# A change to a kernel

A Trainium2 kernel in Tile. Each change is traced through the code before it is run; then its result is given, and at the end why.

## The inputs

From the reference program:

~~~python
D_MODEL = 1024
BATCH = 1
SEQ = 512
DEPTH = 2
MIX_WIDTH = 2 * D_MODEL
SSD_WIDTH = D_MODEL
SSD_HEAD_DIM = 64
SSD_HEADS = SSD_WIDTH // SSD_HEAD_DIM
SSD_GROUPS = 4
SSD_STATE = 128
SSD_CHUNK = 128
CONV_WIDTH = 5
CONV_CH = SSD_WIDTH + 2 * SSD_GROUPS * SSD_STATE
S5_WIDTH = MIX_WIDTH - SSD_WIDTH
S5_GROUP_CH = 16
S5_GROUPS = S5_WIDTH // S5_GROUP_CH
S5_STATE = 64
D_FF = 4 * D_MODEL
IN_PROJ = SSD_WIDTH + CONV_CH + 2 * SSD_HEADS + S5_WIDTH
DEEPNORM_ALPHA = (2 * DEPTH) ** 0.25
DEEPNORM_BETA = (8 * DEPTH) ** -0.25
NORM_EPS = 1e-5
kernel_name = 'hybrid_ssd_s5_deepnorm_encoder'
_drawn_inputs = setup_inputs
def setup_inputs(seed: int = 0) -> dict:
    key = jax.random.key(seed)
    ks = jax.random.split(key, 32)
    f32 = jnp.float32
    nrm = lambda k, shape, s: jax.random.normal(k, shape, f32) * s
    L = DEPTH
    dt0 = jnp.exp(jax.random.uniform(ks[5], (L, 2, SSD_HEADS), f32, math.log(1e-3), math.log(1e-1)))
    n_idx = jnp.arange(S5_STATE, dtype=f32)
    return {
        'x': nrm(ks[0], (BATCH, SEQ, D_MODEL), 1.0),
        'ln_in_g': 1.0 + nrm(ks[1], (D_MODEL,), 0.02),
        'ln_in_b': nrm(ks[2], (D_MODEL,), 0.02),
        'w_in': nrm(ks[3], (L, D_MODEL, IN_PROJ), D_MODEL ** -0.5),
        'conv_w': nrm(ks[4], (L, CONV_WIDTH, CONV_CH), CONV_WIDTH ** -0.5),
        'conv_b': nrm(ks[6], (L, CONV_CH), 0.02),
        'dt_bias': dt0 + jnp.log(-jnp.expm1(-dt0)),
        'a_log': jnp.log(jax.random.uniform(ks[7], (L, 2, SSD_HEADS), f32, 1.0, 16.0)),
        'ssd_d': 1.0 + nrm(ks[8], (L, SSD_HEADS), 0.1),
        'ssd_norm_w': 1.0 + nrm(ks[9], (L, SSD_WIDTH), 0.02),
        's5_a_re': -0.5 + nrm(ks[10], (L, 2, S5_GROUPS, S5_STATE), 0.01),
        's5_a_im': jnp.pi * n_idx + nrm(ks[11], (L, 2, S5_GROUPS, S5_STATE), 0.01),
        's5_log_step': jax.random.uniform(ks[12], (L, 2, S5_GROUPS), f32, math.log(1e-3), math.log(1e-1)),
        's5_b_re': nrm(ks[13], (L, S5_GROUPS, S5_STATE, S5_GROUP_CH), (2 * S5_GROUP_CH) ** -0.5),
        's5_b_im': nrm(ks[14], (L, S5_GROUPS, S5_STATE, S5_GROUP_CH), (2 * S5_GROUP_CH) ** -0.5),
        's5_c_re': nrm(ks[15], (L, 2, S5_GROUPS, S5_GROUP_CH, S5_STATE), 0.5),
        's5_c_im': nrm(ks[16], (L, 2, S5_GROUPS, S5_GROUP_CH, S5_STATE), 0.5),
        's5_d': nrm(ks[17], (L, S5_WIDTH), 0.5),
        'w_glu': nrm(ks[18], (L, S5_WIDTH, S5_WIDTH), S5_WIDTH ** -0.5),
        'b_glu': nrm(ks[19], (L, S5_WIDTH), 0.02),
        's5_norm_w': 1.0 + nrm(ks[20], (L, S5_WIDTH), 0.02),
        'w_out': nrm(ks[21], (L, MIX_WIDTH, D_MODEL), MIX_WIDTH ** -0.5 * DEEPNORM_BETA),
        'ln1_g': 1.0 + nrm(ks[22], (L, D_MODEL), 0.02),
        'ln1_b': nrm(ks[23], (L, D_MODEL), 0.02),
        'w_mlp1': nrm(ks[24], (L, D_MODEL, D_FF), D_MODEL ** -0.5),
        'w_mlp2': nrm(ks[25], (L, D_FF, D_MODEL), D_FF ** -0.5 * DEEPNORM_BETA),
        'ln2_g': 1.0 + nrm(ks[26], (L, D_MODEL), 0.02),
        'ln2_b': nrm(ks[27], (L, D_MODEL), 0.02),
    }
def setup_inputs(seed=0):
    import zlib
    import numpy as np
    out = dict(_drawn_inputs(seed))
    spreads = {}
    factors = {'conv_b': 5.097,
     'ssd_d': 3.274,
     'ssd_norm_w': 7.838,
     's5_a_re': 8.0,
     'b_glu': 8.0,
     's5_norm_w': 8.0}
    for name, (base, spread) in spreads.items():
        noise = np.random.default_rng([zlib.crc32(name.encode()), seed]).standard_normal(out[name].shape)
        drawn = base * np.exp(spread * noise) if base else spread * noise
        out[name] = __import__('jax').numpy.asarray(drawn.astype(out[name].dtype))
    for name, factor in factors.items():
        out[name] = (out[name] * factor).astype(out[name].dtype)
    return out
~~~

## The kernel

This version passes the check below. Parts that the changes do not touch are left out, as marked.

~~~python
import math
from contextlib import ExitStack
import numpy as np
import concourse.bass as bass
import concourse.tile as tile
from concourse import mybir
from concourse._compat import with_exitstack
F32 = mybir.dt.float32
F32R = mybir.dt.float32r
I32 = mybir.dt.int32
AF = mybir.ActivationFunctionType
ALU = mybir.AluOpType
PSUM = mybir.MemoryType.PSUM if hasattr(mybir, "MemoryType") else bass.MemoryType.PSUM
DRAM = bass.MemoryType.DRAM
D = 1024
TC = dict(schedule_with_timeline_sim=True)
T = 512
L = 2
ALPHA = (2 * L) ** 0.25
EPS = 1e-5
LOG2E = 1.4426950408889634
MAGIC = 12582912.0
# ... lines 23 to 27 left out
CST = {"id": (0, 128), "U": (128, 256), "Lo": (256, 384), "mf": (384, 896), "mb": (896, 1408),
       "i16": (1408, 1424), "isf": (1424, 1425), "isb": (1425, 1426), "ones": (1426, 1554)}
NCST = 1554
SP = {"cw": (0, 80), "cb": (80, 96), "dtb": (96, 97), "alog": (97, 98), "D": (98, 106), "nw": (106, 114),
      "s5d": (114, 122), "bglu": (122, 130), "s5nw": (130, 138), "are": (138, 202), "aim": (202, 266),
      "lst": (266, 330)}
NSP = 330
@with_exitstack
def kernel_body(ctx: ExitStack, tc: tile.TileContext, A, out, depth=L, dbg=None):
    nc = tc.nc
    V, G, S, PE = nc.vector, nc.gpsimd, nc.scalar, nc.tensor
    dbg = dbg or {}
    def dump(name, ap):
        if name in dbg:
            nc.sync.dma_start(dbg[name], ap)
    per = ctx.enter_context(tc.tile_pool(name="per", bufs=1))
    wp = ctx.enter_context(tc.tile_pool(name="wp", bufs=3))
    ps = ctx.enter_context(tc.tile_pool(name="ps", bufs=1, space=bass.MemoryType.PSUM))
    dr = ctx.enter_context(tc.tile_pool(name="dr", bufs=1, space=DRAM))
    NB = {"mm": 3, "ss": 2, "s5": 3}
    def psum(tag, name, cols=512):
        return ps.tile([128, cols], F32, tag=tag, name=name, bufs=NB[tag], padded_shape=[128, 512])
    cst = per.tile([128, NCST], F32, tag="cst", name="cst")
    def C(n):
        a, b = CST[n]
        return cst[:, a:b]
    mhalf = per.tile([128, 4], F32, tag="mhalf", name="mhalf")
    G.memset(mhalf, -0.5)
    ident = C("id")
    def wunit(src, e=None):
        e = e or V
        raw = wp.tile([128, 1024], F32, tag="raw", name="raw", bufs=3)
        nc.sync.dma_start(raw, src)
        hi = wp.tile([128, 1024], F32R, tag="whi", name="whi")
        lo = wp.tile([128, 1024], F32R, tag="wlo", name="wlo")
        with tc.high_priority():
            S.activation(hi, raw, AF.Copy)
            e.tensor_tensor(lo, raw, hi.bitcast(F32), op=ALU.subtract)
        return hi, lo
    def mm3(o, sh, sl, mh, ml, first, last):
        PE.matmul(o, lhsT=sh, rhs=mh, start=first, stop=False)
        PE.matmul(o, lhsT=sh, rhs=ml, start=False, stop=False)
        PE.matmul(o, lhsT=sl, rhs=mh, start=False, stop=last)
    def new_hT():
        hi = per.tile([128, 8, T], F32R, tag="hThi", name="hThi")
        lo = per.tile([128, 8, T], F32R, tag="hTlo", name="hTlo")
        return hi, lo
    def proj_mms(o, w, act, t0, t1):
        for k in range(8):
            ks = slice(k * 128, (k + 1) * 128)
            mm3(o[:, t0:t1], w[0][:, ks], w[1][:, ks], act[k][0][:, t0:t1], act[k][1][:, t0:t1], k == 0, k == 7)
    def proj_tile(src, act, tag, name, e=None):
        w = wunit(src, e)
        o = psum(tag, name)
        proj_mms(o, w, act, 0, T)
        return o
    def proj_halves(srcs, act, tag, name):
        ws = [wunit(x) for x in srcs]
        os_ = [psum(tag, name) for _ in srcs]
        for hf in range(2):
            for w, o in zip(ws, os_):
                proj_mms(o, w, act, hf * 256, hf * 256 + 256)
        return os_
    def layer_norm(pool, h, t, gb, hT):
        x = h[t]
        st = pool.tile([128, 2, 6], F32, tag="st", name="st", bufs=2)
        for i in range(2):
            V.bn_stats(out=st[:, i], in_=x[:, i * 512:(i + 1) * 512])
        mv = pool.tile([128, 2], F32, tag="mv", name="mv", bufs=2)
        V.bn_aggr(out=mv, in_=st)
        ve = pool.tile([128, 1], F32, tag="ve", name="ve", bufs=2)
        V.tensor_scalar(ve, mv[:, 1:2], EPS, None, op0=ALU.add)
        rs = pool.tile([128, 1], F32, tag="rs", name="rs", bufs=2)
        G.tensor_tensor(rs, ve, mhalf[:, 0:1], op=ALU.pow)
        V.scalar_tensor_tensor(x, x, mv[:, 0:1], gb[:, 0], op0=ALU.subtract, op1=ALU.mult)
        V.scalar_tensor_tensor(x, x, rs, gb[:, 1], op0=ALU.mult, op1=ALU.add)
        if hT is None:
            return
        for q in range(2):
            p = psum("ss", "lnT")
            for k in range(4):
                kk = 4 * q + k
                PE.transpose(p[:, k * 128:(k + 1) * 128], x[:, kk * 128:(kk + 1) * 128], ident)
            pv = p.rearrange("p (k t) -> p k t", k=4)
            hi = hT[0][:, 4 * q:4 * q + 4, t * 128:(t + 1) * 128]
            lo = hT[1][:, 4 * q:4 * q + 4, t * 128:(t + 1) * 128]
            S.activation(hi, pv, AF.Copy)
            V.tensor_tensor(lo, pv, hi.bitcast(F32), op=ALU.subtract)
        S.activation(x, x, AF.Copy, scale=ALPHA)
    def load_gb(pool, i):
        gb = pool.tile([128, 2, D], F32, tag="gb", name="gb", bufs=1)
        nc.sync.dma_start(gb, A["ln"][i:i + 1].to_broadcast([128, 2, D]))
        return gb
    def acts(hT):
        return [(hT[0][:, k], hT[1][:, k]) for k in range(8)]
    def aexp(pool, e, o, x, n):
        def t(nm, dt=F32):
            return pool.tile([128, n], dt, tag="ae_" + nm, name="ae_" + nm, bufs=1)
# ... lines 126 to 135 left out
        V.scalar_tensor_tensor(o, q, 1.0, ii.bitcast(F32), op0=ALU.add, op1=ALU.mult)
    def params(l, pool):
        sp = per.tile([128, NSP], F32, tag="sp", name="sp", bufs=2)
        nc.sync.dma_start(sp, A["sp"][l])
        def P_(n, i=None):
            a, b = SP[n]
            return sp[:, a:b] if i is None else sp[:, a + i:a + i + 1]
        def t(nm, n=64):
            return pool.tile([128, n], F32, tag="pp_" + nm, name="pp_" + nm, bufs=1)
# ... lines 145 to 149 left out
        Acol = per.tile([128, 1], F32, tag="Acol", name="Acol", bufs=2)
# ... lines 151 to 153 left out
        V.tensor_tensor(x, P_("are"), step, op=ALU.mult)
# ... lines 155 to 167 left out
        pw = per.tile([128, 2, 2, 9, 32], F32, tag="pw", name="pw", bufs=1)
# ... lines 169 to 173 left out
        ta = pool.tile([128, 2, 4, 32], F32, tag="pp_ta", name="pp_ta", bufs=1)
        for m in (1, 2, 4):
            for dd in range(2):
# ... lines 177 to 179 left out
                orr, oi = pw[:, 0, dd, m + 1:2 * m + 1], pw[:, 1, dd, m + 1:2 * m + 1]
                t1, t2 = ta[:, 0, 0:m], ta[:, 1, 0:m]
                V.tensor_tensor(t1, ar, br, op=ALU.mult)
                V.tensor_tensor(t2, ai, bi, op=ALU.mult)
                V.tensor_tensor(orr, t1, t2, op=ALU.subtract)
                V.tensor_tensor(t1, ar, bi, op=ALU.mult)
                V.tensor_tensor(t2, ai, br, op=ALU.mult)
                V.tensor_tensor(oi, t1, t2, op=ALU.add)
        l8 = per.tile([128, 2, 2, 64], F32, tag="l8", name="l8", bufs=1)
        v4 = lambda a: a.rearrange("p (d q) -> p d q", d=2)
        for i in range(2):
            V.tensor_copy(v4(l8[:, 0, i]), pw[:, 0, :, 8])
        V.tensor_scalar(v4(l8[:, 1, 0]), pw[:, 1, :, 8], -1.0, None, op0=ALU.mult)
        V.tensor_copy(v4(l8[:, 1, 1]), pw[:, 1, :, 8])
        co = per.tile([128, 2, 64], F32, tag="co", name="co", bufs=1)
        den, nr, t1 = t("den"), t("nr"), t("t1")
        V.tensor_tensor(den, P_("are"), P_("are"), op=ALU.mult)
        V.tensor_tensor(t1, P_("aim"), P_("aim"), op=ALU.mult)
        V.tensor_tensor(den, den, t1, op=ALU.add)
        V.reciprocal(out=den, in_=den)
        V.tensor_scalar(v2(nr), pw[:, 0, :, 1], -1.0, None, op0=ALU.add)
        li = pw[:, 1, :, 1]
        V.tensor_tensor(co[:, 0], nr, P_("are"), op=ALU.mult)
# ... lines 203 to 205 left out
        V.tensor_tensor(v2(co[:, 1]), li, v2(P_("are")), op=ALU.mult)
# ... lines 207 to 209 left out
        pd = dr.tile([2, 2, 8, 32, 128], F32, tag="pd", name="pd", bufs=2)
        for ri in range(2):
# ... lines 212 to 217 left out
            rows = pool.tile([128, 4, 128], F32, tag="pp_rows", name="pp_rows", bufs=1)
# ... lines 219 to 223 left out
    def dt_prep(l, pool, hT, prm):
        wd = pool.tile([128, 8, 32], F32, tag="wd", name="wd", bufs=1)
# ... lines 226 to 234 left out
        def t(nm, n=128):
            return pool.tile([128, n], F32, tag="dt_" + nm, name="dt_" + nm, bufs=1)
# ... lines 237 to 239 left out
        S.activation(e, e, AF.Exp, scale=-1.0)
        V.tensor_scalar(z, e, 2.0, None, op0=ALU.add)
        V.reciprocal(out=z, in_=z)
        V.tensor_tensor(z, z, e, op=ALU.mult)
        V.tensor_tensor(z2, z, z, op=ALU.mult)
# ... lines 245 to 247 left out
        V.scalar_tensor_tensor(q, q, 1.0, z, op0=ALU.add, op1=ALU.mult)
        V.tensor_scalar(v, v, 0.0, None, op0=ALU.max)
        V.scalar_tensor_tensor(dt, q, 2.0, v, op0=ALU.mult, op1=ALU.add)
        a = z2
        V.tensor_scalar(a, dt, prm["A"], None, op0=ALU.mult)
# ... lines 253 to 266 left out
        V.tensor_tensor(dec, dec, dt, op=ALU.mult)
        ad = dr.tile([16, 2, 2, 4, 128], F32, tag="ad", name="ad", bufs=2)
# ... lines 269 to 275 left out
        V.tensor_scalar(tb, one, tot, None, op0=ALU.mult)
        PE.matmul(p[:, 256:384], lhsT=tb, rhs=ident, start=True, stop=True)
        fac = per.tile([128, 3, 4, 2, 16], F32, tag="fac", name="fac", bufs=1)
        S.activation(fac.rearrange("p a c d h -> p (a c d h)"), p[:, 0:384], AF.Copy)
        return dict(ad=ad, dtT=fac[:, 0], dec=fac[:, 1], tot=fac[:, 2])
    def s5_u(pool, o, Ud, m):
        us = per.tile([128, 8, 64], F32, tag="us", name="us", bufs=1)
        S.activation(us, o.rearrange("p (c j) -> p j c", j=8)[:, ::-1], AF.Copy)
        nc.scalar.dma_start(Ud[:, m].rearrange("j p c -> p j c"), us)
    def s5_loadU(pool, Ud, m0, n, bufs):
        U = pool.tile([128, 8 * n, 64], F32, tag="U", name="U", bufs=bufs)
        for j in range(8):
            nc.sync.dma_start(U[16 * j:16 * j + 16], Ud[j, m0:m0 + n].rearrange("m (g h) c -> h (m g) c", h=16))
        return U
    def s5_v(l, pool, prm, U, XV, m):
        B = pool.tile([128, 2, 512], F32, tag="Bv", name="Bv", bufs=1)
        nc.sync.dma_start(B.rearrange("p r c -> p (r c)"),
                          A["bb"][l, m].unsqueeze(0).to_broadcast([8, 16, 1024]))
        for dd in range(2):
            P = pool.tile([128, 2, 512], F32, tag="Pv", name="Pv", bufs=3)
# ... lines 296 to 298 left out
            W = pool.tile([128, 2, 512], F32, tag="Wv", name="Wv", bufs=2)
            t1 = pool.tile([128, 512], F32, tag="tv%d" % dd, name="tv", bufs=1)
# ... lines 301 to 304 left out
            if dd:
                t1 = pool.tile([128, 512], F32, tag="tv0", name="tv", bufs=1)
            V.tensor_tensor(W[:, 1], P[:, 0], B[:, 1], op=ALU.mult)
            V.tensor_tensor(t1, P[:, 1], B[:, 0], op=ALU.mult)
            V.tensor_tensor(W[:, 1], W[:, 1], t1, op=ALU.add)
            p = psum("s5", "v_ps")
            pv = p.rearrange("p (r q c) -> p r q c", r=2, q=4)
            for q in range(4):
                for ri in range(2):
                    for a in range(2):
                        g = 2 * q + a
                        u = U[:, 8 * (m % 4) + g]
                        if dd:
                            u = u[:, ::-1]
                        PE.matmul(pv[64 * a:64 * a + 64, ri, q], lhsT=W[:, ri, g * 64:(g + 1) * 64], rhs=u,
                                  start=True, stop=True, tile_position=(0, 64 * a))
            S.activation(XV[:, :, dd, 4 * m:4 * m + 4, 1:64], pv[:, :, :, 0:63], AF.Copy)
    def s5_scan(pool, prm, XV):
        l8 = prm["l8"]
        X = XV.rearrange("p r d q c -> p r (d q) c")
        for k in range(1, 63):
            t1 = pool.tile([128, 2, 64], F32, tag="sc1", name="sc1", bufs=1)
            t2 = pool.tile([128, 2, 64], F32, tag="sc2", name="sc2", bufs=1)
            V.tensor_tensor(t1, X[:, :, :, k], l8[:, 0], op=ALU.mult)
            V.tensor_tensor(t2, X[:, ::-1, :, k], l8[:, 1], op=ALU.mult)
            V.tensor_tensor(t1, t1, t2, op=ALU.add)
            V.tensor_tensor(X[:, :, :, k + 1], X[:, :, :, k + 1], t1, op=ALU.add)
    def s5_w(l, wy, pool, prm, KKd, m):
        P_, pw, co = prm["P"], prm["pw"], prm["co"]
        cb_ = wy.tile([128, 512], F32, tag="cb", name="cb", bufs=1)
        nc.sync.dma_start(cb_, A["cb"][l, m])
        cc = cb_[:, 0:256].rearrange("p (r d q h) -> p r d q h", r=2, d=2, q=4)
        bt = cb_[:, 256:512].rearrange("p (r q c) -> p r q c", r=2, q=4)
        cp = wy.tile([128, 2, 2, 4, 16], F32, tag="cp", name="cp", bufs=1)
        t1 = wy.tile([128, 2, 4, 16], F32, tag="tc1", name="tc1", bufs=1)
        t2 = wy.tile([128, 2, 4, 16], F32, tag="tc2", name="tc2", bufs=1)
        def cob(ri):
            return co[:, ri].rearrange("p (d q) -> p d q", d=2)[:, :, 4 * m:4 * m + 4].unsqueeze(3).to_broadcast(
                [128, 2, 4, 16])
        V.tensor_tensor(t1, cc[:, 0], cob(0), op=ALU.mult)
        V.tensor_tensor(t2, cc[:, 1], cob(1), op=ALU.mult)
        V.tensor_tensor(cp[:, 0], t1, t2, op=ALU.subtract)
        V.tensor_tensor(t1, cc[:, 0], cob(1), op=ALU.mult)
        V.tensor_tensor(t2, cc[:, 1], cob(0), op=ALU.mult)
        V.scalar_tensor_tensor(cp[:, 1], t1, -1.0, t2, op0=ALU.mult, op1=ALU.subtract)
        W = {}
        for dd in range(2):
            w = wy.tile([128, 2, 4, 8, 16], F32, tag="Wy", name="Wy", bufs=8)
            W[dd] = w
            def pb(ri):
                a = pw[:, ri, dd, 1:9, 4 * m:4 * m + 4].rearrange("p k q -> p q k")
                if dd:
                    a = a[:, :, ::-1]
                return a.unsqueeze(3).to_broadcast([128, 4, 8, 16])
            def cpb(i):
                return cp[:, i, dd].unsqueeze(2).to_broadcast([128, 4, 8, 16])
            t1 = wy.tile([128, 4, 8, 16], F32, tag="tw%d" % dd, name="tw", bufs=1)
            e = G if dd else V
            e.tensor_tensor(w[:, 0], cpb(0), pb(0), op=ALU.mult)
            e.tensor_tensor(t1, cpb(1), pb(1), op=ALU.mult)
            e.tensor_tensor(w[:, 0], w[:, 0], t1, op=ALU.add)
            e.tensor_tensor(w[:, 1], cpb(1), pb(0), op=ALU.mult)
            e.tensor_tensor(t1, cpb(0), pb(1), op=ALU.mult)
            e.tensor_tensor(w[:, 1], w[:, 1], t1, op=ALU.subtract)
        p = psum("s5", "kk_ps")
        for dd in range(2):
            for ri in range(2):
                for q in range(4):
                    PE.matmul(p[32 * q:32 * q + 32, 128 * dd:128 * dd + 128], lhsT=bt[:, ri, q],
                              rhs=W[dd][:, ri, q].rearrange("p i h -> p (i h)"),
                              start=(ri == 0), stop=(ri == 1), tile_position=(0, 32 * q))
        for dd in range(2):
            for ri in range(2):
                for q in range(4):
                    PE.matmul(p[32 * q:32 * q + 32, 256:272], lhsT=bt[:, ri, q], rhs=cp[:, ri, dd, q],
                              start=(dd == 0 and ri == 0), stop=(dd == 1 and ri == 1), tile_position=(0, 32 * q))
        kk = pool.tile([128, 240], F32, tag="kk", name="kk", bufs=2)
        V.scalar_tensor_tensor(kk[:, 112:128], C("i16"), P_("s5d", m), p[:, 256:272], op0=ALU.mult, op1=ALU.add)
        S.activation(kk[:, 0:112], p[:, 144:256], AF.Copy)
        S.activation(kk[:, 128:240], p[:, 0:112], AF.Copy)
        nc.scalar.dma_start(KKd[128 * m:128 * m + 128], kk)
        return W
    def s5_y(pool, Ud, XV, Gd, KKd, m, W):
        U = s5_loadU(pool, Ud, m, 2, 2)
        Gt = pool.tile([128, 16, 128], F32, tag="Gt", name="Gt", bufs=1)
        for j in range(8):
            nc.sync.dma_start(Gt[16 * j:16 * j + 16],
                              KKd[128 * m:128 * m + 256, 16 * j:16 * j + 128].rearrange("(g h) f -> h g f", h=16))
        gs = pool.tile([128, 8, 2, 64], F32, tag="gs", name="gs", bufs=2)
        for x in range(2):
            ya = psum("s5", "y_a")
            yb = psum("s5", "y_b")
            yv = [ya[:, 0:256].rearrange("p (q c) -> p q c", q=4), yb[:, 0:256].rearrange("p (q c) -> p q c", q=4)]
            for q in range(4):
                for a in range(2):
                    g = 8 * x + 2 * q + a
                    PE.matmul(yv[a][:, q], lhsT=Gt[:, g], rhs=U[:, g], start=True, stop=False)
                for dd in range(2):
                    for ri in range(2):
                        for a in range(2):
                            xs = XV[64 * a:64 * a + 64, ri, dd, 4 * (m + x) + q, 0:64]
                            if dd:
                                xs = xs[:, ::-1]
                            PE.matmul(yv[a][:, q],
                                      lhsT=W[m + x][dd][64 * a:64 * a + 64, ri, q].rearrange("p i h -> p (i h)"),
                                      rhs=xs, start=False, stop=(dd == 1 and ri == 1), tile_position=(64 * a, 0))
            for a in range(2):
                S.activation(gs[:, 4 * x:4 * x + 4, a], yv[a], AF.Gelu_apprx_tanh)
        for i in range(8):
            nc.scalar.dma_start(Gd[128 * m:128 * m + 256, i].rearrange("(g h) c -> h g c", h=16),
                                gs[16 * i:16 * i + 16].rearrange("p q a c -> p (q a) c"))
    def conv_tile(l, pool, act, prm, ti):
        P_ = prm["P"]
        o = proj_tile(A["wi"][l, ti], act, "mm", "xbc_ps", G)
        a = pool.tile([128, T], F32, tag="xbc", name="xbc", bufs=4)
        cw = P_("cw")
        wk = [cw[:, 5 * ti + k:5 * ti + k + 1] for k in range(5)]
        S.activation(a, o, AF.Identity, bias=P_("cb", ti), scale=wk[2])
        V.scalar_tensor_tensor(a[:, 1:], o[:, :T - 1], wk[1], a[:, 1:], op0=ALU.mult, op1=ALU.add)
        V.scalar_tensor_tensor(a[:, :T - 1], o[:, 1:], wk[3], a[:, :T - 1], op0=ALU.mult, op1=ALU.add)
        V.scalar_tensor_tensor(a[:, 2:], o[:, :T - 2], wk[0], a[:, 2:], op0=ALU.mult, op1=ALU.add)
        V.scalar_tensor_tensor(a[:, :T - 2], o[:, 2:], wk[4], a[:, :T - 2], op0=ALU.mult, op1=ALU.add)
        S.activation(a, a, AF.Silu)
        return a
    def to_rows(pool, src, tag, bufs):
        p = psum("s5", tag + "_ps")
        for c in range(4):
            PE.transpose(p[:, c * 128:(c + 1) * 128], src[:, c * 128:(c + 1) * 128], ident)
        o = pool.tile([128, 4, 128], F32, tag=tag, name=tag, bufs=bufs)
        S.activation(o, p.rearrange("p (c n) -> p c n", c=4), AF.Copy)
        return o
    def ssd_group(l, pool, act, prm, dtp, g, yd, ssq):
        P_ = prm["P"]
        BT = conv_tile(l, pool, act, prm, 8 + g)
        CT = conv_tile(l, pool, act, prm, 12 + g)
        B = to_rows(pool, BT, "Brow", 1)
        p = psum("s5", "cb_ps")
        for c in range(4):
            s = slice(c * 128, (c + 1) * 128)
            PE.matmul(p[:, s], lhsT=BT[:, s], rhs=CT[:, s], start=True, stop=True)
        CB = []
        for nm in ("U", "Lo"):
            t = pool.tile([128, 4, 128], F32, tag="CB" + nm, name="CB" + nm, bufs=1)
# ... lines 448 to 450 left out
        for j in range(2):
            ct = 2 * g + j
            xT = conv_tile(l, pool, act, prm, ct)
            X = to_rows(pool, xT, "Xrow", 1)
            St = []
            for dd in range(2):
                c0 = dd
                xd = pool.tile([128, 3, 2, 64], F32, tag="xd", name="xd", bufs=1)
# ... lines 459 to 461 left out
                sp_ = psum("s5", "st_ps")
                for i in range(3):
                    PE.matmul(sp_[:, i * 128:(i + 1) * 128], lhsT=B[:, c0 + i],
                              rhs=xd[:, i].rearrange("p h q -> p (h q)"), start=True, stop=True)
                s_ = pool.tile([128, 3, 128], F32, tag="S", name="S", bufs=3)
                order = [0, 1, 2] if dd == 0 else [2, 1, 0]
                S.activation(s_[:, order[0]], sp_[:, order[0] * 128:order[0] * 128 + 128], AF.Copy)
                for a_, b_ in ((order[0], order[1]), (order[1], order[2])):
                    for h in range(2):
                        V.scalar_tensor_tensor(
# ... lines 472 to 476 left out
            for h in range(2):
                hh = 2 * ct + h
                E = pool.tile([128, T], F32, tag="E", name="E", bufs=2)
                E2 = pool.tile([128, T], F32, tag="tmp", name="E2", bufs=3)
                abe = pool.tile([128, 2, 2, T], F32, tag="ab", name="ab", bufs=2)
# ... lines 482 to 488 left out
                w = pool.tile([128, 4, 128], F32, tag="w", name="w", bufs=1)
                w2 = pool.tile([128, 4, 128], F32, tag="tmp", name="w2", bufs=3)
# ... lines 491 to 509 left out
            V.scalar_tensor_tensor(y, xT, P_("D", ct), yp, op0=ALU.mult, op1=ALU.add)
            zp = proj_tile(A["wi"][l, 24 + ct], act, "mm", "z_ps", G)
            z = pool.tile([128, T], F32, tag="tmp", name="z", bufs=3)
# ... lines 513 to 520 left out
    def rms_col(ssq, name):
        p = psum("mm", "rms_ps", 4)
        for t in range(4):
            PE.matmul(p[:, t:t + 1], lhsT=ssq[:, t * 128:(t + 1) * 128], rhs=C("ones")[:, 0:1], start=True, stop=True)
        r = per.tile([128, 4], F32, tag="r_" + name, name="r_" + name, bufs=1)
        V.tensor_scalar(r, p[:, 0:4], 1.0 / D, EPS, op0=ALU.mult, op1=ALU.add)
        G.tensor_tensor(r, r, mhalf, op=ALU.pow)
        return r
    PT = ["mm", "mm", "mm", "ss"]
    def rows_proj(units, act, evac, last_done=None):
        for n in range(2):
            o = [psum(PT[t], "rp%d" % t) for t in range(4)]
# ... lines 533 to 544 left out
    def pool_(name, **kw):
        return tc.tile_pool(name=name, bufs=1, reuse_waits="tile", **kw)
    def h_tiles(pool):
        return [pool.tile([128, D], F32, tag="h%d" % t, name="h%d" % t, bufs=1) for t in range(4)]
    hd = dr.tile([4, 128, D], F32, tag="hd", name="hd", bufs=1)
    hT = new_hT()
    with pool_("ini") as pool:
# ... lines 552 to 556 left out
        for t in range(4):
            layer_norm(pool, h, t, gb, hT)
            nc.sync.dma_start(hd[t], h[t])
        prm = params(0, pool)
    for l in range(depth):
        act = acts(hT)
        P_ = prm["P"]
        Ud = dr.tile([8, 8, 128, 64], F32, tag="Ud", name="Ud", bufs=2)
        Gd = dr.tile([D, 8, 64], F32, tag="Gd", name="Gd", bufs=2)
        KKd = dr.tile([D, 240], F32, tag="KKd", name="KKd", bufs=2)
        yd = dr.tile([8, 128, T], F32, tag="yd", name="yd", bufs=2)
        with pool_("xv%d" % l) as xvp:
            XV = xvp.tile([128, 2, 2, 32, 64], F32, tag="XV", name="XV", bufs=1)
            G.memset(XV[:, :, :, :, 0:1], 0.0)
            ssq = per.tile([128, T], F32, tag="ssq", name="ssq", bufs=1)
            os_ = proj_halves([A["wi"][l, 16 + m] for m in range(3)], act, "mm", "u_ps")
            with pool_("dt%d" % l, side="right") as pool:
                dtp = dt_prep(l, pool, hT, prm)
            vgg = pool_("vg%d" % l, side="right")
            vg = vgg.__enter__()
            for m in range(8):
                o = os_[m] if m < 3 else proj_tile(A["wi"][l, 16 + m], act, "mm", "u_ps")
                s5_u(vg, o, Ud, m)
            for m in range(8):
                if m % 4 == 0:
                    U = s5_loadU(vg, Ud, m, 4, 1)
                s5_v(l, vg, prm, U, XV, m)
            s5_scan(per, prm, XV)
            with pool_("sd%d" % l) as pool:
                for g in range(4):
                    ssd_group(l, pool, act, prm, dtp, g, yd, ssq)
            vgg.__exit__(None, None, None)
            hpg = pool_("hp%d" % l, side="right")
            h = h_tiles(hpg.__enter__())
            for t in range(4):
                nc.sync.dma_start(h[t], hd[t])
            with pool_("sy%d" % l) as pool:
                W = {}
                for m in range(0, 10, 2):
                    for x in range(2):
                        if m < 8:
                            W[m + x] = s5_w(l, pool, pool, prm, KKd, m + x)
                    if m:
                        s5_y(pool, Ud, XV, Gd, KKd, m - 2, W)
                r1 = rms_col(ssq, "ssd")
                yT = new_hT()
                for k in range(8):
                    y = pool.tile([128, T], F32, tag="yl", name="yl", bufs=2)
                    nc.sync.dma_start(y, yd[k])
                    S.activation(yT[0][:, k], y, AF.Copy, scale=P_("nw", k))
                    V.scalar_tensor_tensor(yT[1][:, k], y, P_("nw", k), yT[0][:, k].bitcast(F32), op0=ALU.mult,
                                           op1=ALU.subtract)
                def ev_ssd(t, n, o):
                    hs = h[t][:, n * 512:(n + 1) * 512]
                    V.scalar_tensor_tensor(hs, o, r1[:, t:t + 1], hs, op0=ALU.mult, op1=ALU.add)
                rows_proj(A["wo"][l, 0], acts(yT), ev_ssd)
        with pool_("mo%d" % l) as pool:
            gT = []
            for k in range(8):
                gr = pool.tile([128, T], F32, tag="gr", name="gr", bufs=2)
                nc.sync.dma_start(gr, Gd[128 * k:128 * k + 128].rearrange("p i c -> p (i c)"))
                gh = pool.tile([128, T], F32R, tag="ahi", name="ahi", bufs=9)
                gl = pool.tile([128, T], F32R, tag="alo", name="alo", bufs=9)
                S.activation(gh, gr, AF.Copy)
                V.tensor_tensor(gl, gr, gh.bitcast(F32), op=ALU.subtract)
                gT.append((gh, gl))
            ssq = per.tile([128, T], F32, tag="ssq", name="ssq", bufs=1)
            vT = []
            for m in range(8):
                o = proj_tile(A["wg"][l, m], gT, "s5", "glu_ps")
                gr = pool.tile([128, T], F32, tag="gr", name="gr", bufs=2)
                nc.sync.dma_start(gr, Gd[128 * m:128 * m + 128].rearrange("p i c -> p (i c)"))
                sg = pool.tile([128, T], F32, tag="sg", name="sg", bufs=2)
                S.activation(sg, o, AF.Sigmoid, bias=P_("bglu", m))
                v = pool.tile([128, T], F32, tag="v", name="v", bufs=2)
                V.tensor_tensor(v.rearrange("p (c i) -> p i c", i=8), gr.rearrange("p (i c) -> p i c", i=8),
                                sg.rearrange("p (i c) -> p i c", i=8), op=ALU.mult)
                vh = pool.tile([128, T], F32R, tag="vhi", name="vhi", bufs=8)
                vl = pool.tile([128, T], F32R, tag="vlo", name="vlo", bufs=8)
                S.activation(vh, v, AF.Copy, scale=P_("s5nw", m))
                V.scalar_tensor_tensor(vl, v, P_("s5nw", m), vh.bitcast(F32), op0=ALU.mult, op1=ALU.subtract)
                S.activation(sg, v, AF.Square)
                if m == 0:
                    G.tensor_copy(ssq, sg)
# ... lines 641 to 646 left out
            def ev_s5(t, n, o):
                hs = h[t][:, n * 512:(n + 1) * 512]
                V.scalar_tensor_tensor(hs, o, r2[:, t:t + 1], hs, op0=ALU.mult, op1=ALU.add)
                if n == 1:
                    layer_norm(pool, h, t, gb, hT)
            rows_proj(A["wo"][l, 1], vT, ev_s5)
            act = acts(hT)
            gb = load_gb(pool, 2 + 2 * l)
            final = l == depth - 1
            hT = None if final else new_hT()
            def mlp_up(q):
                hid = []
                if q == 0:
                    os_ = proj_halves([A["w1"][l, m] for m in range(3)], act, "s5", "up_ps")
                for m in range(8):
                    o = os_[m] if q == 0 and m < 3 else proj_tile(A["w1"][l, 8 * q + m], act, "s5", "up_ps")
                    r = pool.tile([128, T], F32, tag="sg", name="hr", bufs=2)
                    S.activation(r, o, AF.Relu)
                    G.tensor_tensor(r, r, r, op=ALU.mult)
                    hh = pool.tile([128, T], F32R, tag="ahi", name="ahi", bufs=9)
                    hl = pool.tile([128, T], F32R, tag="alo", name="alo", bufs=9)
                    S.activation(hh, r, AF.Copy)
                    V.tensor_tensor(hl, r, hh.bitcast(F32), op=ALU.subtract)
                    hid.append((hh, hl))
                return hid
            for q in range(4):
                hid = mlp_up(q)
                def ev(t, n, o, q=q):
                    hs = h[t][:, n * 512:(n + 1) * 512]
                    V.tensor_tensor(hs, hs, o, op=ALU.add)
                    if q == 3 and n == 1:
                        layer_norm(pool, h, t, gb, hT)
                        if final:
                            nc.sync.dma_start(out[t * 128:(t + 1) * 128], h[t])
                        else:
                            nc.sync.dma_start(hd[t], h[t])
# ... lines 683 to 686 left out
def prepare(inp):
    f = lambda n: np.asarray(inp[n])
    o = {}
    o["x"] = f("x").reshape(T, D)
    def stat(w):
        l, k, n = w.shape
        return w.reshape(l, 8, 128, n // 128, 128).transpose(0, 3, 2, 1, 4).reshape(l, n // 128, 128, 1024)
    w = f("w_in")
    wx = stat(w[:, :, 1024:3072])
    wu = stat(w[:, :, 3104:])
    wz = stat(w[:, :, :1024])
    o["wi"] = np.concatenate([wx, wu, wz], axis=1)
    o["wd"] = w[:, :, 3072:3104].reshape(L, 8, 128, 32).transpose(0, 2, 1, 3)
    o["wg"] = stat(f("w_glu"))
    o["w1"] = stat(f("w_mlp1"))
    def mov(w):
        l, k, n = w.shape
        q = k // 1024
        return w.reshape(l, q, 4, 2, 128, 2, 512).transpose(0, 1, 5, 2, 4, 3, 6).reshape(l, q, 2, 4, 128, 1024)
    o["wo"] = mov(f("w_out"))
    o["w2"] = mov(f("w_mlp2"))
    o["ln"] = np.stack([np.stack([f("ln_in_g"), f("ln_in_b")])]
                       + [np.stack([f("ln%d_g" % i)[l], f("ln%d_b" % i)[l]]) for l in range(L) for i in (1, 2)])
    sp = np.zeros((L, 128, NSP), np.float32)
    def put(n, a):
        s, e = SP[n]
        sp[:, :, s:e] = a
    put("cw", f("conv_w").reshape(L, 5, 16, 128).transpose(0, 3, 2, 1).reshape(L, 128, 80))
    put("cb", f("conv_b").reshape(L, 16, 128).transpose(0, 2, 1))
    rows = lambda a: np.tile(a.reshape(L, 1, 32), (1, 4, 1)).reshape(L, 128, 1)
    put("dtb", rows(f("dt_bias")))
    put("alog", rows(f("a_log")))
    put("D", np.repeat(f("ssd_d"), 64, axis=1).reshape(L, 8, 128).transpose(0, 2, 1))
    col = lambda a: a.reshape(L, 8, 128).transpose(0, 2, 1)
    put("nw", col(f("ssd_norm_w")))
    put("s5d", col(f("s5_d")))
    put("bglu", col(f("b_glu")))
    put("s5nw", col(f("s5_norm_w")))
    ap = lambda a: a.reshape(L, 2, 32, 2, 64).transpose(0, 3, 4, 1, 2).reshape(L, 128, 64)
    put("are", ap(f("s5_a_re")))
    put("aim", ap(f("s5_a_im")))
    put("lst", ap(np.broadcast_to(f("s5_log_step")[..., None], (L, 2, 64, 64))))
    o["sp"] = sp
    cc = np.stack([f("s5_c_re"), f("s5_c_im")], 1)
    cc = cc.reshape(L, 2, 2, 8, 4, 2, 16, 64).transpose(0, 3, 5, 7, 1, 2, 4, 6).reshape(L, 8, 128, 256)
    bb = np.stack([f("s5_b_re"), f("s5_b_im")], 1)
    o["bb"] = bb.transpose(0, 4, 1, 2, 3).reshape(L, 16, 2, 8, 512).transpose(0, 3, 1, 2, 4).reshape(L, 8, 16, 1024)
# ... lines 734 to 741 left out
    def cput(n, a):
        i, j = CST[n]
        c[:, i:j] = a
# ... lines 745 to 747 left out
    cput("mf", np.tile(t > s, (1, 4)))
    cput("mb", np.tile(t < s, (1, 4)))
# ... lines 750 to 757 left out
def kernel(**inputs):
    import concourse.bacc as _bacc
    from concourse.bass_utils import run_bass_kernel_spmd as _run
    arrays = prepare(inputs)
    nc = _bacc.Bacc("TRN2", target_bir_lowering=False, num_devices=1)
    A = {n: nc.dram_tensor("in_" + n, a.shape, mybir.dt.from_np(a.dtype), kind="ExternalInput").ap()
         for n, a in arrays.items()}
    out = nc.dram_tensor("out_0_dram", (T, D), F32, kind="ExternalOutput").ap()
    with tile.TileContext(nc) as tc:
        kernel_body(tc, A, out)
    r = _run(nc, [{"in_" + n: a for n, a in arrays.items()}], core_ids=[0])
    return r.results[0]["out_0_dram"].reshape(1, T, D)
~~~

## The check

Each version is built for the chip and then run in the instruction-level simulator with its race detector on. The run must end, and the outputs must be finite and agree with the reference within bounds. A version can fail by a data race, a semaphore race, a deadlock, NaN or inf, wrong values, a read of memory that it has not written, or a refusal by the build. The simulator fills memory that was never written with NaN and refuses most reads of bytes that still belong to an earlier tile. Tile gives a tile its slot at its first write; tiles of one tag take their slots in the order in which the code first writes them, while other ready work may be reordered; a deadlock over slots is found when the kernel is built.

## Change 1, to the kernel above

~~~diff
--- before.py
+++ after.py
@@ -44,7 +44,7 @@
     wp = ctx.enter_context(tc.tile_pool(name="wp", bufs=3))
     ps = ctx.enter_context(tc.tile_pool(name="ps", bufs=1, space=bass.MemoryType.PSUM))
     dr = ctx.enter_context(tc.tile_pool(name="dr", bufs=1, space=DRAM))
-    NB = {"mm": 3, "ss": 2, "s5": 3}
+    NB = {"mm": 3, "ss": 1, "sm": 2, "s5": 2}
     def psum(tag, name, cols=512):
         return ps.tile([128, cols], F32, tag=tag, name=name, bufs=NB[tag], padded_shape=[128, 512])
     cst = per.tile([128, NCST], F32, tag="cst", name="cst")
@@ -104,7 +104,7 @@
         if hT is None:
             return
         for q in range(2):
-            p = psum("ss", "lnT")
+            p = psum("sm", "lnT")
             for k in range(4):
                 kk = 4 * q + k
                 PE.transpose(p[:, k * 128:(k + 1) * 128], x[:, kk * 128:(kk + 1) * 128], ident)
@@ -185,8 +185,8 @@
                 V.tensor_tensor(t1, ar, bi, op=ALU.mult)
                 V.tensor_tensor(t2, ai, br, op=ALU.mult)
                 V.tensor_tensor(oi, t1, t2, op=ALU.add)
-        l8 = per.tile([128, 2, 2, 64], F32, tag="l8", name="l8", bufs=1)
-        v4 = lambda a: a.rearrange("p (d q) -> p d q", d=2)
+        l8 = per.tile([128, 2, 2, 32, 2], F32, tag="l8", name="l8", bufs=1)
+        v4 = lambda a: a.rearrange("p q d -> p d q")
         for i in range(2):
             V.tensor_copy(v4(l8[:, 0, i]), pw[:, 0, :, 8])
         V.tensor_scalar(v4(l8[:, 1, 0]), pw[:, 1, :, 8], -1.0, None, op0=ALU.mult)
@@ -313,22 +313,21 @@
                 for ri in range(2):
                     for a in range(2):
                         g = 2 * q + a
-                        u = U[:, 8 * (m % 4) + g]
-                        if dd:
-                            u = u[:, ::-1]
-                        PE.matmul(pv[64 * a:64 * a + 64, ri, q], lhsT=W[:, ri, g * 64:(g + 1) * 64], rhs=u,
-                                  start=True, stop=True, tile_position=(0, 64 * a))
-            S.activation(XV[:, :, dd, 4 * m:4 * m + 4, 1:64], pv[:, :, :, 0:63], AF.Copy)
+                        PE.matmul(pv[64 * a:64 * a + 64, ri, q], lhsT=W[:, ri, g * 64:(g + 1) * 64],
+                                  rhs=U[:, 8 * (m % 4) + g], start=True, stop=True, tile_position=(0, 64 * a))
+            S.activation(XV[:, :, 4 * m:4 * m + 4, 64 * dd + 1 - dd:64 * dd + 64 - dd], pv[:, :, :, dd:63 + dd],
+                         AF.Copy)
     def s5_scan(pool, prm, XV):
         l8 = prm["l8"]
-        X = XV.rearrange("p r d q c -> p r (d q) c")
         for k in range(1, 63):
-            t1 = pool.tile([128, 2, 64], F32, tag="sc1", name="sc1", bufs=1)
-            t2 = pool.tile([128, 2, 64], F32, tag="sc2", name="sc2", bufs=1)
-            V.tensor_tensor(t1, X[:, :, :, k], l8[:, 0], op=ALU.mult)
-            V.tensor_tensor(t2, X[:, ::-1, :, k], l8[:, 1], op=ALU.mult)
+            t1 = pool.tile([128, 2, 32, 2], F32, tag="sc1", name="sc1", bufs=1)
+            t2 = pool.tile([128, 2, 32, 2], F32, tag="sc2", name="sc2", bufs=1)
+            x = XV[:, :, :, k:128 - k:127 - 2 * k]
+            x1 = XV[:, :, :, k + 1:127 - k:125 - 2 * k]
+            V.tensor_tensor(t1, x, l8[:, 0], op=ALU.mult)
+            V.tensor_tensor(t2, x[:, ::-1], l8[:, 1], op=ALU.mult)
             V.tensor_tensor(t1, t1, t2, op=ALU.add)
-            V.tensor_tensor(X[:, :, :, k + 1], X[:, :, :, k + 1], t1, op=ALU.add)
+            V.tensor_tensor(x1, x1, t1, op=ALU.add)
     def s5_w(l, wy, pool, prm, KKd, m):
         P_, pw, co = prm["P"], prm["pw"], prm["co"]
         cb_ = wy.tile([128, 512], F32, tag="cb", name="cb", bufs=1)
@@ -349,7 +348,7 @@
         V.scalar_tensor_tensor(cp[:, 1], t1, -1.0, t2, op0=ALU.mult, op1=ALU.subtract)
         W = {}
         for dd in range(2):
-            w = wy.tile([128, 2, 4, 8, 16], F32, tag="Wy", name="Wy", bufs=8)
+            w = wy.tile([128, 2, 4, 8, 16], F32, tag="Wy", name="Wy", bufs=6)
             W[dd] = w
             def pb(ri):
                 a = pw[:, ri, dd, 1:9, 4 * m:4 * m + 4].rearrange("p k q -> p q k")
@@ -384,35 +383,34 @@
         S.activation(kk[:, 128:240], p[:, 0:112], AF.Copy)
         nc.scalar.dma_start(KKd[128 * m:128 * m + 128], kk)
         return W
-    def s5_y(pool, Ud, XV, Gd, KKd, m, W):
-        U = s5_loadU(pool, Ud, m, 2, 2)
+    def s5_y(pool, Ud, XV, gF, KKd, m, W):
+        U = s5_loadU(pool, Ud, m, 2, 1)
         Gt = pool.tile([128, 16, 128], F32, tag="Gt", name="Gt", bufs=1)
         for j in range(8):
             nc.sync.dma_start(Gt[16 * j:16 * j + 16],
                               KKd[128 * m:128 * m + 256, 16 * j:16 * j + 128].rearrange("(g h) f -> h g f", h=16))
-        gs = pool.tile([128, 8, 2, 64], F32, tag="gs", name="gs", bufs=2)
+        gs = pool.tile([128, 8, 8, 16], F32, tag="gs", name="gs", bufs=1)
         for x in range(2):
-            ya = psum("s5", "y_a")
-            yb = psum("s5", "y_b")
-            yv = [ya[:, 0:256].rearrange("p (q c) -> p q c", q=4), yb[:, 0:256].rearrange("p (q c) -> p q c", q=4)]
+            y = psum("s5", "y5")
+            yv = y.rearrange("p (q f) -> p q f", q=4)
             for q in range(4):
                 for a in range(2):
                     g = 8 * x + 2 * q + a
-                    PE.matmul(yv[a][:, q], lhsT=Gt[:, g], rhs=U[:, g], start=True, stop=False)
+                    PE.matmul(yv[64 * a:64 * a + 64, q], lhsT=U[:, g], rhs=Gt[:, g], start=True, stop=False,
+                              tile_position=(0, 64 * a))
                 for dd in range(2):
                     for ri in range(2):
                         for a in range(2):
-                            xs = XV[64 * a:64 * a + 64, ri, dd, 4 * (m + x) + q, 0:64]
-                            if dd:
-                                xs = xs[:, ::-1]
-                            PE.matmul(yv[a][:, q],
-                                      lhsT=W[m + x][dd][64 * a:64 * a + 64, ri, q].rearrange("p i h -> p (i h)"),
-                                      rhs=xs, start=False, stop=(dd == 1 and ri == 1), tile_position=(64 * a, 0))
-            for a in range(2):
-                S.activation(gs[:, 4 * x:4 * x + 4, a], yv[a], AF.Gelu_apprx_tanh)
-        for i in range(8):
-            nc.scalar.dma_start(Gd[128 * m:128 * m + 256, i].rearrange("(g h) c -> h g c", h=16),
-                                gs[16 * i:16 * i + 16].rearrange("p q a c -> p (q a) c"))
+                            PE.matmul(yv[64 * a:64 * a + 64, q], lhsT=XV[64 * a:64 * a + 64, ri, 4 * (m + x) + q, 64 * dd:64 * dd + 64],
+                                      rhs=W[m + x][dd][64 * a:64 * a + 64, ri, q].rearrange("p i h -> p (i h)"),
+                                      start=False, stop=(dd == 1 and ri == 1), tile_position=(64 * a, 64 * a))
+            S.activation(gs[:, :, 4 * x:4 * x + 4].rearrange("p i q h -> p q i h"),
+                         y.rearrange("p (q i h) -> p q i h", q=4, i=8), AF.Gelu_apprx_tanh)
+        for ih in range(2):
+            p = psum("s5", "gT_ps")
+            for i in range(4):
+                PE.transpose(p[:, i * 128:(i + 1) * 128], gs[:, 4 * ih + i].rearrange("p q h -> p (q h)"), ident)
+            S.activation(gF[:, 4 * ih:4 * ih + 4], p.rearrange("p (i a c) -> p i a c", i=4, a=2), AF.Copy)
     def conv_tile(l, pool, act, prm, ti):
         P_ = prm["P"]
         o = proj_tile(A["wi"][l, ti], act, "mm", "xbc_ps", G)
@@ -427,7 +425,7 @@
         S.activation(a, a, AF.Silu)
         return a
     def to_rows(pool, src, tag, bufs):
-        p = psum("s5", tag + "_ps")
+        p = psum("sm", tag + "_ps")
         for c in range(4):
             PE.transpose(p[:, c * 128:(c + 1) * 128], src[:, c * 128:(c + 1) * 128], ident)
         o = pool.tile([128, 4, 128], F32, tag=tag, name=tag, bufs=bufs)
@@ -438,7 +436,7 @@
         BT = conv_tile(l, pool, act, prm, 8 + g)
         CT = conv_tile(l, pool, act, prm, 12 + g)
         B = to_rows(pool, BT, "Brow", 1)
-        p = psum("s5", "cb_ps")
+        p = psum("sm", "cb_ps")
         for c in range(4):
             s = slice(c * 128, (c + 1) * 128)
             PE.matmul(p[:, s], lhsT=BT[:, s], rhs=CT[:, s], start=True, stop=True)
@@ -459,7 +457,7 @@
                 G.tensor_tensor(xd, X[:, c0:c0 + 3].rearrange("p c (h q) -> p c h q", h=2),
                                 dtp["dec"][:, c0:c0 + 3, dd, 2 * ct:2 * ct + 2].unsqueeze(3).to_broadcast([128, 3, 2, 64]),
                                 op=ALU.mult)
-                sp_ = psum("s5", "st_ps")
+                sp_ = psum("sm", "st_ps")
                 for i in range(3):
                     PE.matmul(sp_[:, i * 128:(i + 1) * 128], lhsT=B[:, c0 + i],
                               rhs=xd[:, i].rearrange("p h q -> p (h q)"), start=True, stop=True)
@@ -562,12 +560,11 @@
         act = acts(hT)
         P_ = prm["P"]
         Ud = dr.tile([8, 8, 128, 64], F32, tag="Ud", name="Ud", bufs=2)
-        Gd = dr.tile([D, 8, 64], F32, tag="Gd", name="Gd", bufs=2)
         KKd = dr.tile([D, 240], F32, tag="KKd", name="KKd", bufs=2)
         yd = dr.tile([8, 128, T], F32, tag="yd", name="yd", bufs=2)
         with pool_("xv%d" % l) as xvp:
-            XV = xvp.tile([128, 2, 2, 32, 64], F32, tag="XV", name="XV", bufs=1)
-            G.memset(XV[:, :, :, :, 0:1], 0.0)
+            XV = xvp.tile([128, 2, 32, 128], F32, tag="XV", name="XV", bufs=1)
+            G.memset(XV[:, :, :, 0::127], 0.0)
             ssq = per.tile([128, T], F32, tag="ssq", name="ssq", bufs=1)
             os_ = proj_halves([A["wi"][l, 16 + m] for m in range(3)], act, "mm", "u_ps")
             with pool_("dt%d" % l, side="right") as pool:
@@ -587,17 +584,18 @@
                     ssd_group(l, pool, act, prm, dtp, g, yd, ssq)
             vgg.__exit__(None, None, None)
             hpg = pool_("hp%d" % l, side="right")
-            h = h_tiles(hpg.__enter__())
+            hp = hpg.__enter__()
+            h = h_tiles(hp)
+            gF = [hp.tile([128, 8, 2, 64], F32, tag="gF%d" % b, name="gF%d" % b, bufs=1) for b in range(4)]
             for t in range(4):
                 nc.sync.dma_start(h[t], hd[t])
             with pool_("sy%d" % l) as pool:
                 W = {}
-                for m in range(0, 10, 2):
-                    for x in range(2):
-                        if m < 8:
-                            W[m + x] = s5_w(l, pool, pool, prm, KKd, m + x)
-                    if m:
-                        s5_y(pool, Ud, XV, Gd, KKd, m - 2, W)
+                for m in range(9):
+                    if m < 8:
+                        W[m] = s5_w(l, pool, pool, prm, KKd, m)
+                    if m and m % 2 == 0:
+                        s5_y(pool, Ud, XV, gF[m // 2 - 1], KKd, m - 2, W)
                 r1 = rms_col(ssq, "ssd")
                 yT = new_hT()
                 for k in range(8):
@@ -613,23 +611,21 @@
         with pool_("mo%d" % l) as pool:
             gT = []
             for k in range(8):
-                gr = pool.tile([128, T], F32, tag="gr", name="gr", bufs=2)
-                nc.sync.dma_start(gr, Gd[128 * k:128 * k + 128].rearrange("p i c -> p (i c)"))
-                gh = pool.tile([128, T], F32R, tag="ahi", name="ahi", bufs=9)
-                gl = pool.tile([128, T], F32R, tag="alo", name="alo", bufs=9)
-                S.activation(gh, gr, AF.Copy)
-                V.tensor_tensor(gl, gr, gh.bitcast(F32), op=ALU.subtract)
+                gr = gF[k // 2][:, :, k % 2]
+                gh = pool.tile([128, T], F32R, tag="ahi", name="ahi", bufs=8)
+                gl = pool.tile([128, T], F32R, tag="alo", name="alo", bufs=8)
+                ghv, glv = (x.rearrange("p (i c) -> p i c", i=8) for x in (gh, gl))
+                S.activation(ghv, gr, AF.Copy)
+                V.tensor_tensor(glv, gr, ghv.bitcast(F32), op=ALU.subtract)
                 gT.append((gh, gl))
             ssq = per.tile([128, T], F32, tag="ssq", name="ssq", bufs=1)
             vT = []
             for m in range(8):
                 o = proj_tile(A["wg"][l, m], gT, "s5", "glu_ps")
-                gr = pool.tile([128, T], F32, tag="gr", name="gr", bufs=2)
-                nc.sync.dma_start(gr, Gd[128 * m:128 * m + 128].rearrange("p i c -> p (i c)"))
-                sg = pool.tile([128, T], F32, tag="sg", name="sg", bufs=2)
+                sg = pool.tile([128, T], F32, tag="sg", name="sg", bufs=3)
                 S.activation(sg, o, AF.Sigmoid, bias=P_("bglu", m))
-                v = pool.tile([128, T], F32, tag="v", name="v", bufs=2)
-                V.tensor_tensor(v.rearrange("p (c i) -> p i c", i=8), gr.rearrange("p (i c) -> p i c", i=8),
+                v = pool.tile([128, T], F32, tag="sg", name="v", bufs=3)
+                V.tensor_tensor(v.rearrange("p (c i) -> p i c", i=8), gF[m // 2][:, :, m % 2],
                                 sg.rearrange("p (i c) -> p i c", i=8), op=ALU.mult)
                 vh = pool.tile([128, T], F32R, tag="vhi", name="vhi", bufs=8)
                 vl = pool.tile([128, T], F32R, tag="vlo", name="vlo", bufs=8)
@@ -657,14 +653,14 @@
             def mlp_up(q):
                 hid = []
                 if q == 0:
-                    os_ = proj_halves([A["w1"][l, m] for m in range(3)], act, "s5", "up_ps")
+                    os_ = proj_halves([A["w1"][l, m] for m in range(2)], act, "s5", "up_ps")
                 for m in range(8):
-                    o = os_[m] if q == 0 and m < 3 else proj_tile(A["w1"][l, 8 * q + m], act, "s5", "up_ps")
-                    r = pool.tile([128, T], F32, tag="sg", name="hr", bufs=2)
+                    o = os_[m] if q == 0 and m < 2 else proj_tile(A["w1"][l, 8 * q + m], act, "s5", "up_ps")
+                    r = pool.tile([128, T], F32, tag="sg", name="hr", bufs=3)
                     S.activation(r, o, AF.Relu)
                     G.tensor_tensor(r, r, r, op=ALU.mult)
-                    hh = pool.tile([128, T], F32R, tag="ahi", name="ahi", bufs=9)
-                    hl = pool.tile([128, T], F32R, tag="alo", name="alo", bufs=9)
+                    hh = pool.tile([128, T], F32R, tag="ahi", name="ahi", bufs=8)
+                    hl = pool.tile([128, T], F32R, tag="alo", name="alo", bufs=8)
                     S.activation(hh, r, AF.Copy)
                     V.tensor_tensor(hl, r, hh.bitcast(F32), op=ALU.subtract)
                     hid.append((hh, hl))
@@ -697,13 +693,16 @@
     wz = stat(w[:, :, :1024])
     o["wi"] = np.concatenate([wx, wu, wz], axis=1)
     o["wd"] = w[:, :, 3072:3104].reshape(L, 8, 128, 32).transpose(0, 2, 1, 3)
-    o["wg"] = stat(f("w_glu"))
+    b_, a_, q_, h_ = np.meshgrid(np.arange(4), np.arange(2), np.arange(8), np.arange(16), indexing="ij")
+    pm = (16 * (2 * (8 * b_ + q_) + a_) + h_).reshape(-1)
+    o["wg"] = stat(f("w_glu")[:, pm][:, :, pm])
     o["w1"] = stat(f("w_mlp1"))
     def mov(w):
         l, k, n = w.shape
         q = k // 1024
         return w.reshape(l, q, 4, 2, 128, 2, 512).transpose(0, 1, 5, 2, 4, 3, 6).reshape(l, q, 2, 4, 128, 1024)
-    o["wo"] = mov(f("w_out"))
+    wo = f("w_out")
+    o["wo"] = mov(np.concatenate([wo[:, :D], wo[:, D:][:, pm]], axis=1))
     o["w2"] = mov(f("w_mlp2"))
     o["ln"] = np.stack([np.stack([f("ln_in_g"), f("ln_in_b")])]
                        + [np.stack([f("ln%d_g" % i)[l], f("ln%d_b" % i)[l]]) for l in range(L) for i in (1, 2)])
@@ -720,8 +719,8 @@
     col = lambda a: a.reshape(L, 8, 128).transpose(0, 2, 1)
     put("nw", col(f("ssd_norm_w")))
     put("s5d", col(f("s5_d")))
-    put("bglu", col(f("b_glu")))
-    put("s5nw", col(f("s5_norm_w")))
+    put("bglu", col(f("b_glu")[:, pm]))
+    put("s5nw", col(f("s5_norm_w")[:, pm]))
     ap = lambda a: a.reshape(L, 2, 32, 2, 64).transpose(0, 3, 4, 1, 2).reshape(L, 128, 64)
     put("are", ap(f("s5_a_re")))
     put("aim", ap(f("s5_a_im")))
@@ -763,7 +762,7 @@
     A = {n: nc.dram_tensor("in_" + n, a.shape, mybir.dt.from_np(a.dtype), kind="ExternalInput").ap()
          for n, a in arrays.items()}
     out = nc.dram_tensor("out_0_dram", (T, D), F32, kind="ExternalOutput").ap()
-    with tile.TileContext(nc) as tc:
+    with tile.TileContext(nc, **TC) as tc:
         kernel_body(tc, A, out)
     r = _run(nc, [{"in_" + n: a for n, a in arrays.items()}], core_ids=[0])
     return r.results[0]["out_0_dram"].reshape(1, T, D)
~~~

### Trace

**Step 1. The hunks.**
- `NB`: banks mm 3, ss 1, sm 2, s5 2.
- `lnT`, `to_rows`, `cb_ps`, `st_ps` go to tag sm.
- `l8` becomes [128,2,2,32,2]; `v4` transposes.
- `s5_v` drops the reversal of `u` and writes XV in a new layout.
- `s5_scan` steps both directions with a two-element slice.
- `Wy` goes from 8 to 6 slots.
- `s5_y` swaps operands, uses one bank for both `a`, and transposes into `gF`.
- `Gd` goes; XV and its memset change.
- `gF` joins the hp pool; the m loop runs 0 to 8.
- `gT` and GLU read `gF`; ahi/alo 8; `v` joins tag sg (3).
- `mlp_up` opens with two halves.
- `prepare` permutes by `pm`.
- `TileContext` takes `**TC`, a dict already defined.

**Step 2. PSUM tags.** 3+1+2+2 = 8 banks, the whole of PSUM. `rows_proj` takes mm, mm, mm, ss per n; with one ss slot, n=1's fourth tile follows the evacuation of n=0's. Does `layer_norm`, called from that evacuation, then need ss? It now takes sm, so no cycle arises there. In `ssd_group` the printed sm tiles are evacuated one by one. The PSUM tiles taken in the left-out lines of `ssd_group`, `dt_prep` and `params` are not shown; nothing is guessed about them. In `mlp_up`, `proj_halves` holds two s5 tiles and two of three weight slots; m=2 takes its bank after `os_[0]` is read by Relu. Closed by `m < 2` in both places.

**Step 3. XV contents.** Forward: dd=0 gives slice 1:64 from pv 0:63, as before. Backward: dd=1 gives 64:127 from pv 1:64. The old backward slot c'+1 held v[63-c'], which in natural order c = 62-c' is v[c+1]; the new slot 64+c holds v[c+1] for c = 0 to 62. These agree. The initial states are columns 0 and 127, and `0::127` over 128 columns names exactly those. Columns 1 to 63 and 64 to 126 come from the copies, so nothing stays unwritten.

**Step 4. The scan.** k=1: x is 1:127:125, columns 1 and 126; x1 is 2:126:123, columns 2 and 125. k=30: x is 30:98:67, columns 30 and 97; x1 is 31:97:65, columns 31 and 96. k=62: x is 62:66:3, columns 62 and 65; x1 is 63:65:1, columns 63 and 64. Two elements each time, and the two directions never cross. Shapes are [128,2,32,2] throughout, matching `l8[:, 0]`. Three free dims are used; `w[:, 0]`, `cpb` and `pb` in `s5_w` already form a three-free-dim tensor_tensor of that kind. The sign entries stay at ri=0 for `x[:, ::-1]`. In `params`, `l8[:,0,i]` is [128,32,2], transposed to [128,2,32], equal to `pw[:,0,:,8]`.

**Step 5. Matmuls in `s5_y`.** U[:, g] is K=128, M=64; Gt[:, g] is K=128, N=128; output [64,128] at partitions 64a, tile position (0,64a). This is the transpose of the old product. The state term has lhsT [64,64] and rhs [64,128], both at partition 64a, with output at 64a and position (64a,64a). Starts match positions. One bank holds 4x128 fp32, exactly 512.

Do the starts damage an open group? Groups a=0 and a=1 are open together but lie in quadrants 0-1 and 2-3. The Trainium skill's PSUM page makes the zero region the bank times the quadrants written, so they are independent. Group q ends at dd=1, ri=1 before q+1 starts, and later starts clear bits, not data.

Can row tiles 0 and 64 collide in that bank? The same page quotes AWS that different row tiles may not use one bank at once, while its measured collision is for one bank and quadrant. Here the two row tiles always write different quadrants, since the column tile also moves with a. On the measured rule this is clean; on the quoted rule it is a possible conflict. It stays a residual risk.

**Step 6. Gelu and transposes.** The Gelu copy maps y (q,i,h) to gs[:, i, 4x+q, h]; x=0,1 fills all eight q. The transposes give partition 16·q8+h and columns (i, a, c); two `ih` trips fill all eight i of gF. All gF bytes are written before `gT` reads them. s5 needs two y tiles, then two gT tiles; each has its evacuation before the tile two later, so no wait closes a loop.

**Step 7. Permutation.** Group 16b+8x+2q+a with q8=4x+q is channel 16(2(8b+q8)+a)+h. `pm` at 128(2b+a)+16q8+h is that number. Tile k reads `gF[k // 2][:, :, k % 2]`, so b=k//2, a=k%2. Samples: k=0, p=16 gives channel 32; k=7, p=127 gives 16·63+15 = 1023. Rows and columns of w_glu, b_glu, s5_norm_w and the second half of w_out are permuted alike. `s5d` is used in `s5_w` in natural order and is rightly left. The time order (i c) is unchanged in `gh`, and `v` still converts to (c i).

**Step 8. Slots.** Wy: m=0,1,2 fills six, then y(0) frees W[0], W[1]; m=3 and m=4 take those four; y(2) reads W[2], W[3]. The last trip m=8 only runs y(6). Six suffice. For sg: m=0 takes two slots and m=1's `sg` the third; the fourth tile needs a tile of m=0 released: `v` by its readers, or `sg` by `G.tensor_copy(ssq, sg)` or, for later m, an accumulate in lines left out. ahi/alo: eight live tiles, then the projection reads them before the next eight.

**Step 9. SBUF.** sy: +0, since Wy −8, U −4, gs −4 KiB pay for gF's 16 KiB in hp. In mo: gr −4, ahi/alo −4, v −4, sg +2, gF +16, net +6 KiB. Printed persistent tiles with padding 54,656; wp 36,864; h and gF 32,768; mo 32,768 + 32,768 + 6,144 + 8,192 + 320. Sum 204,480 against about 212,992 bytes. The left-out lines may add params temporaries and other tiles, so the total cannot be closed; about 8 KiB remains.

**Step 10. Weighing.** Layout, scan, permutation and slots agree at every traced index, and no certain fault was found. The riskiest new access is the shared y bank written from two row tiles, closed by the output slice `yv[64 * a:64 * a + 64, q]`, which puts them in different quadrants. Space in mo and the single ss bank come next. The forecast is that it passes.

Verdict before the run: it passes the check (chance of passing: 77 in 100).

### Result

The version passed the check.

## Why change 1 passed

A near version deadlocked:

~~~text
DeadlockException: Deadlock detected!
Tile pw_6738 (needed by I-6739, InstMemset from kernel.py::169) is waiting for a slot of tag 'pw' (without tag= or offset=, a tile's tag is its name) of pool 'per' (bufs=1); all of that tag's slots are held by pw_259.
Tile Wy_3691 (needed by I-3693, InstTensorTensor from kernel.py::363) is waiting for a slot of tag 'Wy' (without tag= or offset=, a tile's tag is its name) of pool 'sy0' (bufs=6); all of that tag's slots are held by Wy_3496, Wy_3504, Wy_3561, Wy_3569, Wy_3626, Wy_3634.
[cut]
~~~

From that version to this one (the hunks that bear on the fault; 5 others are left out):

~~~diff
--- before.py
+++ after.py
@@ -593,9 +592,8 @@
             with pool_("sy%d" % l) as pool:
                 W = {}
-                for m in range(0, 10, 2):
-                    for x in range(2):
-                        if m < 8:
-                            W[m + x] = s5_w(l, pool, pool, prm, KKd, m + x)
-                    if m:
+                for m in range(9):
+                    if m < 8:
+                        W[m] = s5_w(l, pool, pool, prm, KKd, m)
+                    if m and m % 2 == 0:
                         s5_y(pool, Ud, XV, gF[m // 2 - 1], KKd, m - 2, W)
                 r1 = rms_col(ssq, "ssd")
~~~

The place that could most easily have broken is the `Wy` tag, cut from eight slots to six. Each `s5_w` writes two `Wy` tiles, and only `s5_y` reads them last.

The near version ran two `s5_w` calls per trip before `s5_y`. At m=0 it filled four slots. At m=2, `W[2]` took the last two, and `W[3]` needed a seventh while `s5_y` for 0 and 1 stood later in the code.

The message shows this. The six holders come in pairs, 3496/3504, 3561/3569 and 3626/3634, spaced 65 apart. The waiting tile 3691 is 3626 + 65: the first tile of the fourth `s5_w`.

By the rule in the check, tiles of one tag are first written in code order. `kk_ps` of `W[3]` and `y5` share tag `s5`, so `y5` likely could not overtake. The `pw` wait is likely a consequence: `pb` in the stuck `s5_w` still has to read the old `pw`.

Here `for m in range(9):` with `if m and m % 2 == 0:` puts `s5_y` for 0 and 1 right after `W[2]`. At most six tiles are live, and `W[3]` and `W[4]` reuse the freed four.

The starting kernel had the paired loop too. Its `bufs=8` protected it: exactly eight tiles are live at m=2.

The trace in hindsight. Step 8 decided it: "m=0,1,2 fills six, then y(0) frees W[0], W[1]", which is the order that the near version lacked. Recounted, the scan slices, channel 1023, the 204,480-byte sum and the 8 banks all hold. Step 10 ranked the shared `y` bank as riskiest, while the near run shows that the `Wy` order was the narrow place.

The pass settles the open SBUF total of step 9 and the single `ss` bank of step 2, both of which rested partly on left-out lines, as did the later `sg` releases of step 8. It does not settle the row-tile doubt of step 5 on the chip (not run).

To carry over. When a tag's `bufs` is cut in a loop where one call writes its tiles and a later call frees them, count the live tiles at each write in code order. Check also that the freeing call comes before the first write that exceeds the slots, including any PSUM tag that both calls share.
